# A change to a kernel

A Trainium2 kernel in raw Bass. Each change is traced through the code before it is run; then its result is given, and at the end why.

## The inputs

From the reference program:

~~~python
D_MODEL = 2048
BATCH = 1
SEQ = 256
DEPTH = 2
CHUNK = 64
EPS = 1e-6
D_MIX = D_MODEL
D_LRU = D_MIX // 2
LRU_BLOCKS = 16
LRU_BLOCK = D_LRU // LRU_BLOCKS
CONV_WIDTH = 4
LRU_C = 8.0
HEAD_DIM = 64
N_Q_HEADS = (D_MIX - D_LRU) // HEAD_DIM
N_KV_HEADS = 2
Q_PER_KV = N_Q_HEADS // N_KV_HEADS
Q_DIM = N_Q_HEADS * HEAD_DIM
KV_DIM = N_KV_HEADS * HEAD_DIM
IN_COLS = 2 * D_LRU + Q_DIM + 2 * KV_DIM
WINDOW = 128
WINDOW_CHUNKS = WINDOW // CHUNK
S5_GROUP = 16
S5_GROUPS = D_MODEL // S5_GROUP
S5_STATE = 64
D_FF = 4 * D_MODEL
N_EVEN = (DEPTH + 1) // 2
N_ODD = DEPTH // 2
NEG_INF = -1e30
kernel_name = "hybrid_rglru_swa_sink_s5_trunk"
~~~

The reference program's inputs, by name, type and shape:

~~~text
x: float32 [1, 256, 2048]
mix_norm_e: float32 [1, 2048]
w_in_e: float32 [1, 2048, 3328]
conv_w: float32 [1, 4, 1024]
conv_b: float32 [1, 1024]
lru_wa: float32 [1, 16, 64, 64]
lru_ba: float32 [1, 1024]
lru_wx: float32 [1, 16, 64, 64]
lru_bx: float32 [1, 1024]
lru_lambda: float32 [1, 1024]
q_gain: float32 [1, 64]
k_gain: float32 [1, 64]
sinks: float32 [1, 16]
w_out_e: float32 [1, 2048, 2048]
mix_norm_o: float32 [1, 2048]
s5_lam_re: float32 [1, 128, 64]
s5_lam_im: float32 [1, 128, 64]
s5_log_step: float32 [1, 128]
s5_b_re: float32 [1, 128, 64, 16]
s5_b_im: float32 [1, 128, 64, 16]
s5_c_re: float32 [1, 128, 16, 64]
s5_c_im: float32 [1, 128, 16, 64]
s5_d: float32 [1, 2048]
w_glu: float32 [1, 2048, 4096]
ffn_norm: float32 [2, 2048]
w_up: float32 [2, 2048, 8192]
w_down: float32 [2, 8192, 2048]
~~~

## The kernel

This version passes the check below. Parts that the changes do not touch are left out, as marked.

~~~python
from contextlib import ExitStack, contextmanager
import math
import concourse.bass as bass
from concourse import mybir
F32 = mybir.dt.float32
F32R = mybir.dt.float32r
ACT = mybir.ActivationFunctionType
ALU = mybir.AluOpType
AX = mybir.AxisListType
P = 128
D = 2048
L = 256
KC = D // P
EPS = 1e-6
DL = D // 2
LC = DL // P
# ... lines 17 to 26 left out
NU = KC // UK
# ... lines 28 to 44 left out
P_GT = P_XB + 4
P_OUT = P_GT + 4
P_MLP0 = P_OUT + 8
# ... lines 48 to 51 left out
GATE0 = ATT0 + 2 * LC
G_MIX0, G_MIX1, G_FF0, G_FF1, C_D, C_CW, C_CB = 0, 16, 32, 48, 64, 80, 112
# ... lines 54 to 58 left out
    def __init__(self, sem, value=0):
        self.sem, self.start, self.count, self.seen = sem, value, 0, 0
# ... lines 61 to 86 left out
def trunk_kernel(nc, x, mix_norm_e, w_in_e, conv_w, conv_b, lru_wa, lru_ba, lru_wx, lru_bx, lru_lambda,
# ... lines 88 to 91 left out
    with ctx:
        def sb(name, shape, dt=F32, on=ctx):
            return on.enter_context(nc.sbuf_tensor(name, shape, dt))
        def sem(name):
            return ctx.enter_context(nc.semaphore(name))
# ... lines 97 to 103 left out
        with ExitStack() as o:
            xc = sb("xc", [P, LC, L], on=o)
            lr = sb("lr", [P, LC, L], on=o)
# ... lines 107 to 111 left out
        A2 = sb("A2", [P, KC, 2 * L], F32R)
# ... lines 113 to 137 left out
        with ExitStack() as o:
            lt = sb("lt", [P, LC, L], on=o)
# ... lines 140 to 144 left out
        gT = sb("gT", [P, LC, L])
        wax = sb("wax", [P, 2, LC, P])
        with ExitStack() as o:
            la = sb("la", [P, LC, L], on=o)
# ... lines 149 to 153 left out
        cross = sb("cross", [P, 2, 2, L])
# ... lines 155 to 205 left out
        pair_read = sem("pair_read")
# ... lines 207 to 214 left out
        rms_var = sem("rms_var")
        rms_root = sem("rms_root")
        par_t = sem("par_t")
        par_ready = sem("par_ready")
        xt_done = sem("xt_done")
        dve_seq = sem("dve_seq")
        pool_seq = sem("pool_seq")
        s5_exp = sem("s5_exp")
        s5_arg = sem("s5_arg")
        s5_small = sem("s5_small")
        lru_sp = sem("lru_sp")
        xb_ready = sem("xb_ready")
        g_ready = sem("g_ready")
        conv_done = sem("conv_done")
# ... lines 229 to 234 stand in the diff
        lru_h = sem("lru_h")
        lru_y = sem("lru_y")
        qk_sq = sem("qk_sq")
        qk_sum = sem("qk_sum")
        qk_var = sem("qk_var")
        qk_root = sem("qk_root")
        qk_norm = sem("qk_norm")
        qk_wide = sem("qk_wide")
        q_normed = sem("q_normed")
        kd_ready = sem("kd_ready")
        v_t = sem("v_t")
        v_ready = sem("v_ready")
        scored = sem("scored")
        maxed = sem("maxed")
# ... lines 249 to 286 left out
        def steps_of(c):
            return slice(TPC * c, TPC * c + TPC)
# ... lines 289 to 307 left out
                .to_broadcast([P, TPC, 2, NC4])
        def sin_of(c):
            return slot[:, c % NSLOT, S_SIN:S_ALL].rearrange("p (t k n) -> p t k n", t=TPC, k=2)
        root18 = pb[0:NH, 0].rearrange("p n q -> p (n q)")[:, 0:L]
        def out_unit(u):
            return (u // 2, 2 + u % 2) if u < 8 else (u % 4, (u - 8) // 4)
        def out_banks(p):
            b = 2 * ((P_OUT + p) % 2)
            return ps[:, b:b + 2, :] if p < 2 else px[:, 2 * (p - 2):2 * (p - 2) + 2, :]
        def squares_of(j, c):
            return pt[:, j % 2].rearrange("p n q -> p (n q)")[:, c * L:c * L + L]
        def wide_root(half):
            return px[:, half // 2, (half % 2) * L:(half % 2) * L + L]
        def out_before(j):
            return {6: range(5), 7: range(5, 6), 8: range(6, 8)}[j]
# ... lines 323 to 329 stand in the diff
            for j in range(first):
                body(j, j % 2)
            mid = (n_pairs - first - last) // 2
            if mid:
                with trips(eng, mid, *per_pair) as i:
                    body(i * 2 + first, 0)
                    body(i * 2 + (first + 1), 1)
            for j in range(n_pairs - last, n_pairs):
                body(j, j % 2)
        @block.sync
        def _(sp):
            def load_pair(g, wide, row0, col0, turn=0):
                for s in range(NU):
                    if not (isinstance(g, int) and g == 0):
                        sp.wait_ge(lo_split, (g - 1) * NU + (s + 1))
                    src = wide[bass.ds(row0 + (s + turn) % NU * UK * P, UK * P), bass.ds(col0, TW)]
# ... lines 346 to 373 left out
            for k, w in enumerate((lru_wa, lru_wx)):
                for h in range(2):
                    half = slice(64 * h, 64 * h + 64)
# ... lines 377 to 381 left out
            for u in range(4 * NU):
                p, s = out_unit(u)
                sp.wait_ge(lo_split, P_OUT * NU + u - NU + 1)
                src = w_out[s * UK * P:(s + 1) * UK * P, p * TW:(p + 1) * TW]
                sp.dma_start(raw[:, u % NU], src.rearrange("(c p) n -> p c n", p=P)).then_inc(landed[u % NU], 16)
            for j in range(4, 8):
                load_pair(P_OUT + j, w_out, 0, j * TW)
# ... lines 389 to 441 left out
        def _(pe):
# ... lines 443 to 456 left out
            def first_unit(u):
                s, h = divmod(u, 2)
                pe.wait_ge(lo_split, u + 1)
                pe.wait_ge(a1_ready, 2 * (s + 1))
                for t in range(2):
                    for c in range(UK):
                        k = s * UK + c
                        cols = slice(t * P, t * P + P)
                        wide = lambda: mm(ps[:, 2 * h + t, :], Wh[:, u % NU, c, cols], A1[:, k, :],
                                          start=(k == 0), stop=(k == KC - 1))
                        half = lambda: mm(ps[:, 2 * h + t, 0:L], Wl[:, u % NU, c, cols], A1[:, k, 0:L],
                                          start=False, stop=False)
                        if k == KC - 1:
                            half()
                            last = wide()
                        else:
# ... lines 473 to 481 stand in the diff
                    if ready is not None:
                        pe.wait_ge(ready, base + per_unit * (s + 1))
                    for t in range(2):
                        for c in range(UK):
                            n = s * UK + c
                            k = (n + turn * UK) % KC
                            cols = slice(t * P, t * P + P)
                            wide = lambda: mm(ps[:, b + t, :], Wh[:, s, c, cols], A[:, k, :],
                                              start=(n == 0), stop=(n == KC - 1))
                            half = lambda: mm(ps[:, b + t, 0:L], Wl[:, s, c, cols], A[:, k, 0:L],
                                              start=False, stop=False)
                            if n == KC - 1:
                                half()
                                last = wide()
                            else:
                                wide()
                                last = half()
                    last.then_inc(unit_done, 1)
                    if beside:
                        beside(s)
# ... lines 502 to 505 left out
            def phase(g0, n, A, **ready):
                def body(j, d):
                    pair(j + g0, (g0 + d) % 2, A, **ready)
                double_pairs(pe, n, body)
# ... lines 510 to 549 left out
            pair(2, 0, A1)
            head_sums(0)
            head_sums(1)
            for g in range(3, P_XB):
                pair(g, g % 2, A1)
# ... lines 555 to 563 left out
            def scores(i):
# ... lines 565 to 569 left out
                for n in range(NCH):
                    for h in range(2):
                        half = slice(64 * h, 64 * h + 64)
# ... lines 573 to 606 left out
            def beside(n):
                if n == SLOT_SUM:
                    head_sums(4)
                    values()
                if n == SLOT_WIDE:
                    pe.wait_ge(qk_norm, 1)
                    pe.wait_ge(zeroed, 2)
                    pe.wait_ge(v_ready, 1)
                    widen(LC, 7)
                    for i in range(LC - 1):
                        last = widen(i, i)
                    last.then_inc(qk_wide, 1)
                if n == SLOT_Q:
                    pe.wait_ge(kd_ready, 1)
                    widen(LC - 1, 7).then_inc(qk_wide, 1)
                i, odd = divmod(n - ATT0, 2)
                if not odd and 0 <= i < LC:
                    scores(i)
                if not odd and 0 <= i - 2 < LC:
                    transpose_probs(i - 2)
                if odd and 0 <= i - 2 < LC:
                    weigh_values(i - 2)
                if 0 <= n - GATE0 < LC:
                    gates(n - GATE0)
            for g in range(P_XB, P_OUT):
                pair(g, g % 2, A1, beside=lambda s: beside((g - P_XB) * NU + s))
            for u in range(4 * NU):
                p, s = out_unit(u)
                if u == 0:
                    pe.wait_ge(pair_read, P_OUT - 1)
                if u == 2:
                    pe.wait_ge(pair_read, P_OUT)
# ... lines 639 to 641 left out
                    pe.wait_ge(p_copied, LC)
                pe.wait_ge(lo_split, P_OUT * NU + u + 1)
                pe.wait_ge(a2_ready, {2: 4, 3: 8, 0: 12, 1: 16}[s])
                for t in range(2):
                    for c in range(UK):
                        k = s * UK + c
                        cols = slice(t * P, t * P + P)
                        start, stop = (s, c) == (2, 0), (s, c) == (1, UK - 1)
                        wide = lambda: mm(out_banks(p)[:, t, :], Wh[:, u % NU, c, cols], A2[:, k, :], start=start, stop=stop)
                        half = lambda: mm(out_banks(p)[:, t, 0:L], Wl[:, u % NU, c, cols], A2[:, k, 0:L],
                                          start=False, stop=False)
                        if stop:
                            half()
                            last = wide()
                        else:
# ... lines 657 to 663 stand in the diff
                if c >= 1:
                    pe.wait_ge(ct_ready, c)
                for k in range(2):
                    for g in range(2):
                        last = mm(ct_bank()[64 * g:64 * g + 64, k, :], craw[:, k, c, :], identg[:, g], start=True, stop=True)
                last.then_inc(ct_mm, 1)
            def s5_b_rows(c):
                pe.wait_ge(bp_ready, c + 1)
                if c >= 1:
                    pe.wait_ge(win_ready, c)
                for t in range(TPC):
                    for k in range(2):
                        for g in range(2):
                            own = slice(64 * g, 64 * g + 64)
                            n = (2 * t + k) * HD
# ... lines 679 to 681 left out
            def s5_kernels(c):
# ... lines 683 to 685 left out
                for t in range(TPC):
                    for k in range(2):
                        for g in range(2):
                            own = slice(64 * g, 64 * g + 64)
# ... lines 690 to 699 left out
            def mlp(g0, a1_at, a1_unit, a2_at, norm, last_hook=None, hook=None):
                def up(j, d, q=0, quarter0=True):
                    pair(q * 16 + j + g0, (g0 + d) % 2, A1, a1_ready, a1_at, a1_unit)
                    if quarter0 and isinstance(j, int) and j == 0:
                        channel_sum(norm)
                def down(j, d, q=0):
                    pair(q * 16 + j + (g0 + 8), (g0 + d) % 2, A2, a2_ready, q * 8 + a2_at, 2)
# ... lines 707 to 714 left out
                else:
                    double_pairs(pe, 8, up, first=2)
                    double_pairs(pe, 8, down)
                    with pe.Fori(1, QTR - 1) as q:
                        double_pairs(pe, 8, lambda j, d: up(j, d, q, False))
                        double_pairs(pe, 8, lambda j, d: down(j, d, q))
                double_pairs(pe, 8, lambda j, d: up(j, d, QTR - 1, False))
                def last_down(j, d):
                    if last_hook and isinstance(j, int):
                        last_hook(j)
                    down(j, d, QTR - 1)
                double_pairs(pe, 8, last_down, last=2 if last_hook else 0)
            mlp(P_MLP0, 8, 2, 16, 2, hook=prepare)
            def s5_in(c):
# ... lines 729 to 732 left out
                for t in range(TPC):
                    for k in range(2):
                        for g in range(2):
                            own = slice(64 * g, 64 * g + 64)
# ... lines 737 to 740 left out
            def s5_out(c):
                pe.wait_ge(s5_p, c + 1)
                if c >= 1:
                    pe.wait_ge(s5_ge, c)
                direct = slot[:, c % NSLOT, S_DIR:S_COS].rearrange("p (t n) -> p t n", t=TPC)
                for t in range(TPC):
                    for g in range(2):
                        own = slice(64 * g, 64 * g + 64)
                        mm(y_bank()[own, t, :], direct[own, t], us2[own, c % 4, t, :], start=True, stop=False)
                    for k, w, m in ((0, 0, 0), (0, 1, 1), (1, 1, 0), (1, 0, 1)):
                        for g in range(2):
                            own = slice(64 * g, 64 * g + 64)
                            n = S_OUT + (2 * t + k) * HD
                            last = mm(y_bank()[own, t, :], slot[own, c % NSLOT, n:n + HD], pp[own, c % 2, w, t, m, 0:NC4],
                                      start=False, stop=((k, m) == (1, 1)))
                last.then_inc(s5_y, 1)
            channel_sum(3)
            pe.wait_ge(rms_var, 3)
            def glu_piece(n):
                u, t = divmod(n, 2)
                s, d = glu_unit(u)
                if n == 0:
                    pe.wait_ge(pair_read, P_GLU)
# ... lines 764 to 766 left out
                for c in range(UK):
                    k = s * UK + c
                    cols = slice(t * P, t * P + P)
                    wide = lambda: mm(ps[:, 2 * d + t, :], Wh[:, u % NU, c, cols], A2[:, k, :],
                                      start=(k == 0), stop=(k == KC - 1))
                    half = lambda: mm(ps[:, 2 * d + t, 0:L], Wl[:, u % NU, c, cols], A2[:, k, 0:L],
                                      start=False, stop=False)
                    if k == KC - 1:
                        half()
                        last = wide()
                    else:
                        wide()
                        last = half()
                if t == 1:
                    last.then_inc(unit_done, 1)
# ... lines 782 to 790 stand in the diff
            s5_out(KC - 1)
            for n in range(9, 4 * NU):
                glu_piece(n)
            phase(P_GLU + 2, 14, A2)
            def frames_major(i):
                pe.wait_ge(x_final, 73 + i)
                if i >= 2:
                    pe.wait_ge(out_c, i - 1)
                for a in range(2):
                    for c in range(2):
                        last = nc.tensor.transpose(px[:, i % 2, (2 * a + c) * P:(2 * a + c + 1) * P],
                                                   xT[:, 2 * i + c, a * P:a * P + P], ident[:, :])
                last.then_inc(out_t, 1)
            def finished(j):
                for i in out_before(j):
# ... lines 806 to 809 left out
        def _(act):
# ... lines 811 to 819 left out
            def split(g, s):
                act.wait_ge(landed[s], (g + 1) * 16)
                if not (isinstance(g, int) and g == 0):
                    act.wait_ge(unit_done, (g - 1) * NU + (s + 1))
                fn(Wh[:, s], raw[:, s], ACT.Copy).then_inc(hi_split, 1)
            def cross_terms(d, banks=None):
                banks = ps[:, 2 * d:2 * d + 2, :] if banks is None else banks
                fn(cross[:, d], banks[:, :, L:2 * L], ACT.Copy).then_inc(crossed, 1)
            def pair(g, d, nxt=True, before=None, beside=None):
                if nxt:
                    for s in range(NU):
                        split(g + 1, s)
                        if beside:
                            beside(s)
                if before:
                    before()
                act.wait_ge(unit_done, (g + 1) * NU)
                cross_terms(d)
# ... lines 838 to 841 left out
            def operand_from_x(j, col):
                xf.wait(act)
                for c in range(2):
                    last = fn(A1[:, bass.ds(j * 2 + c, 1), 0:L], xT[:, bass.ds(j * 2 + c, 1), :], ACT.Copy,
                              scale=gain(j * 2 + (col + c)))
                hi.inc(last)
            act.wait_ge(gain_ready, 1)
            for i in range(KC // 2):
# ... lines 850 to 855 left out
                if i % 2 == 1:
                    for u in (i - 1, i):
                        split(u // NU, u % NU)
            for a in range(2):
                if a:
                    act.wait_ge(x_squares, a)
                fn(la.rearrange("p c t -> p (c t)"), xin[:, a, :], ACT.Square, accum_out=xsq[:, a:a + 1]).then_inc(x_squares, 1)
            split(2, 0)
            split(2, 1)
            act.wait_ge(unit_done, 2 * NU - 1)
            cross_terms(0)
            split(2, 2)
            act.wait_ge(unit_done, 2 * NU)
            cross_terms(1)
            split(2, 3)
# ... lines 871 to 873 left out
            pair(2, 0)
# ... lines 875 to 880 left out
            pair(3, 1)
            pair(4, 0)
# ... lines 883 to 898 left out
            def attended(i):
# ... lines 900 to 902 left out
                hi.inc(fn(A2[:, LC + i, 0:L], px[:, 3, 0:L], ACT.Copy))
            def gate_tanh(c):
                act.wait_ge(gates_sg, c + 1)
                fn(lt[:, c], lr[:, c], ACT.Tanh, scale=ls[:, 4, c:c + 1])
            def gates(c):
                act.wait_ge(gates_mm, c + 1)
                fn(lr[:, c], px[:, c % 2, 0:L], ACT.Sigmoid, bias=pcol2[:, C_BA + c:C_BA + c + 1])
                fn(li[:, c], px[:, c % 2, L:2 * L], ACT.Sigmoid, bias=pcol2[:, C_BX + c:C_BX + c + 1])\
                    .then_inc(gates_sg, 1)
            def beside(n):
                if n == SLOT_ROOT:
                    act.wait_ge(qk_var, 1)
                    fn(root18[:, :], nv[0:NH, :], ACT.Sqrt).then_inc(qk_root, 1)
                if n == SLOT_Q:
                    act.wait_ge(kd_ready, 1)
                    act.dma_start(kd[64:P, 0, :], kvT[0:64, 0, :]).then_inc(kd_loaded, 16)
                    act.dma_start(kd[0:64, 1, :], kvT[64:P, 0, :]).then_inc(kd_loaded, 16)
                i, odd = divmod(n - ATT0, 2)
                if odd and 0 <= i < LC:
                    softmax_exp(i)
                if not odd and 0 <= i - 2 < LC:
                    copy_probs(i - 2)
                if odd and 0 <= i - 2 < LC:
                    attended(i - 2)
                if 0 <= n - GATE0 < LC:
                    if n == GATE0:
                        act.wait_ge(lru_sp, 1)
                    else:
                        gate_tanh(n - GATE0 - 1)
# ... lines 932 to 937 stand in the diff
                pair(g, g % 2, beside=lambda s: beside((g - P_XB) * NU + s))
            def out_split(u):
                split(P_OUT + u // NU, u % NU)
            def decay_root(h):
                act.wait_ge(lru_m2, h + 1)
                fn(lt[:, 4 * h:4 * h + 4], lt[:, 4 * h:4 * h + 4], ACT.Sqrt).then_inc(lru_m, 1)
            def lru_high(h):
                act.wait_ge(lru_u, LC)
                for c in range(4 * h, 4 * h + 4):
                    act.wait_ge(lru_y, c + 1)
                    hi.inc(fn(A2[:, c, 0:L], gT[:, c], ACT.Copy))
            out_split(4)
            decay_root(0)
            out_split(5)
            decay_root(1)
            out_split(6)
            act.wait_ge(g_ready, 4)
            for c in range(0, LC, 4):
                fn(gT[:, c:c + 4], gT[:, c:c + 4], ACT.Gelu_apprx_tanh).then_inc(lru_h, 1)
            out_split(7)
# ... lines 958 to 971 stand in the diff
            double_pairs(act, 4, out_pair, (hi, 2), (xf, 2))
            def store_frames(j):
                for i in out_before(j):
                    act.wait_ge(out_t, i + 1)
                    fn(xin.rearrange("p a (i d) -> p a i d", i=8)[:, :, i, :],
                       px[:, i % 2, :].rearrange("p (a d) -> p a d", a=2), ACT.Copy).then_inc(out_c, 1)
            def mlp(g0, final, hook=None, last_hook=None):
                def up(j, d, q=0, quarter0=True, beside=None):
                    pair(q * 16 + j + g0, (g0 + d) % 2, beside=beside,
                         before=rms if quarter0 and isinstance(j, int) and j == 0 else None)
                    hid.wait(act)
                    c = (g0 + d) % 2
                    hi.inc(fn(A2[:, bass.ds(j * 2, 2), 0:L], cross[:, c], ACT.Copy))
                def down(j, d, q=0, nxt=True, beside=None):
                    pair(q * 16 + j + (g0 + 8), (g0 + d) % 2, nxt=nxt, beside=beside)
                if hook:
                    for q in range(QTR - 1):
                        for j in range(8):
                            up(j, j % 2, q, q == 0, beside=lambda s: hook(q * 16 + j, s))
                        for j in range(8):
                            down(j, j % 2, q, beside=lambda s: hook(q * 16 + 8 + j, s))
                else:
                    double_pairs(act, 8, up, (hi, 2), (hid, 2), first=2)
                    double_pairs(act, 8, down)
                    with trips(act, QTR - 2, (hi, 8), (hid, 8)) as q:
                        double_pairs(act, 8, lambda j, d: up(j, d, q + 1, False), (hi, 2), (hid, 2))
                        double_pairs(act, 8, lambda j, d: down(j, d, q + 1))
                double_pairs(act, 8, lambda j, d: up(j, d, QTR - 1, False), (hi, 2), (hid, 2))
                xf.skip(8 * (QTR - 1))
                if not final:
                    for j in range(8):
                        down(j, j % 2, QTR - 1, beside=lambda s: last_hook(j, s))
                    last_hook(8, 2)
                else:
                    def last_down(j, d):
                        if isinstance(j, int):
                            store_frames(j)
                        down(j, d, QTR - 1, nxt=not (isinstance(j, int) and j == 7))
                    double_pairs(act, 8, last_down, last=2)
# ... lines 1011 to 1058 left out
            def s5_high(c):
                act.wait_ge(y_loaded[c % 3], 16 * (c // 3 + 1))
                fn(A2[:, c, 0:L], yt[:, c % 3, :], ACT.Copy).then_inc(s5_hi, 1)
# ... lines 1062 to 1064 left out
            for c in range(KC):
# ... lines 1066 to 1070 left out
                if c in (9, 11, 13):
                    split(P_GLU + 1, (c - 9) // 2)
            s5_high(KC - 3)
            split(P_GLU + 1, 3)
# ... lines 1075 to 1077 left out
            def glu_gate(j, c):
                act.wait_ge(pair_read, j + (P_GLU + 1))
                gate.inc(fn(cross[:, c], cross[:, c], ACT.Sigmoid))
# ... lines 1081 to 1085 left out
            def glu(j, d):
                c = (P_GLU + d) % 2
                pair(j + P_GLU, c)
                if d == 1:
                    glu_gate(j, c)
            split(P_GLU + 2, 0)
            split(P_GLU + 2, 1)
            act.wait_ge(unit_done, (P_GLU + 2) * NU - 1)
            cross_terms(P_GLU % 2)
            split(P_GLU + 2, 2)
            act.wait_ge(unit_done, (P_GLU + 2) * NU)
            cross_terms((P_GLU + 1) % 2)
            split(P_GLU + 2, 3)
# ... lines 1099 to 1104 left out
        def _(dve):
            tt, ts, stt = nc.vector.tensor_tensor, nc.vector.tensor_scalar, nc.vector.scalar_tensor_tensor
# ... lines 1107 to 1111 left out
            def link(ins):
                seq.inc(ins)
                seq.again(dve)
            def split(g, s):
                dve.wait_ge(hi_split, g * NU + (s + 1))
                tt(Wl[:, s], raw[:, s], Wh[:, s].bitcast(F32), ALU.subtract).then_inc(lo_split, 1)
# ... lines 1118 to 1133 left out
            for i in range(KC // 2):
# ... lines 1135 to 1137 left out
                for c in range(2):
                    k = 2 * i + c
                    last = stt(A1[:, k, L:2 * L], src[:, c], gain(G_MIX0 + k), A1[:, k, 0:L].bitcast(F32),
                               ALU.mult, ALU.subtract)
                last.then_inc(a1_ready, 1)
                if i % 2 == 1:
                    for u in (i - 1, i):
                        split(u // NU, u % NU)
            def inv_root(v, r, w, done=None):
# ... lines 1147 to 1150 left out
                if done is None:
# ... lines 1152 to 1159 left out
            rs2 = rs[:, :].unsqueeze(1).to_broadcast([P, 2, L])
            def pair(g, d, nxt=True, before=None, beside=None, dest=None):
                if nxt:
                    for s in range(NU):
                        split(g + 1, s)
                        if beside:
                            beside(s)
                if before:
                    before()
                evict(g, d, dest)
            def evict(g, d, dest=None, banks=None):
                dve.wait_ge(crossed, g + 1)
                banks = ps[:, 2 * d:2 * d + 2, :] if banks is None else banks
                tt(cross[:, d] if dest is None else dest, banks[:, :, 0:L], cross[:, d], ALU.add).then_inc(pair_read, 1)
                dve.wait_ge(pair_read, g + 1)
            def projection(g, d, dest, **kw):
                pair(g, d, **kw)
                link(tt(dest, cross[:, d], rs2, ALU.mult))
            def residual(j, d):
                xs = xT[:, bass.ds(j * 2, 2), :]
                tt(xs, xs, cross[:, d], ALU.add).then_inc(x_final, 1)
            def operand_from_x(j, col):
                hi.wait(dve)
                for c in range(2):
                    k = bass.ds(j + c, 1)
                    last = stt(A1[:, k, L:2 * L], xT[:, k, :], gain(j + (col + c)), A1[:, k, 0:L].bitcast(F32),
                               ALU.mult, ALU.subtract)
                last.then_inc(a1_ready, 1)
# ... lines 1188 to 1193 left out
            def s5_arguments(part):
                if part == 0:
# ... lines 1196 to 1200 left out
                    for out_, turn in ((s2, 0.0), (c2, 0.25)):
                        link(ts(tmp, hb, TWO_PI_INV, turn, ALU.mult, ALU.add))
                        link(ts(tmp, tmp, MAGIC, None, ALU.add))
                        link(ts(tmp, tmp, -MAGIC, None, ALU.add))
                        link(stt(out_, tmp, -PI_HI, hb, ALU.mult, ALU.add))
                        link(stt(out_, tmp, -PI_MID, out_, ALU.mult, ALU.add))
                        link(stt(out_, tmp, -PI_LO, out_, ALU.mult, ALU.add))
                        link(ts(out_, out_, 2.0 * math.pi * turn, None, ALU.add))
# ... lines 1209 to 1212 left out
            def softplus(part):
# ... lines 1214 to 1222 left out
                if part == 1:
                    link(tt(S[4], S[4], S[2], ALU.mult))
                    link(ts(S[5], pcol2[:, C_LAM:C_LAM + LC], -1.0, 0.0, ALU.mult, ALU.max))
                    link(stt(S[4], S[4], 2.0, S[5], ALU.mult, ALU.add))
                    link(ts(S[4], S[4], LRU_C, None, ALU.mult))
                    ts(S[5], S[4], -1.0, None, ALU.mult).then_inc(lru_sp, 1)
            def s5_coefficients(part):
# ... lines 1230 to 1237 left out
                if part == 1:
                    link(ts(em1, ea, -1.0, None, ALU.add))
                    link(stt(t1, t1, 2.0, em1, ALU.mult, ALU.subtract))
# ... lines 1241 to 1253 left out
                if part == 3:
                    link(stt(rot1[:, 1, :], sinb, 2.0, cosb, ALU.mult, ALU.mult))
                    link(tt(rot4[:, 0, :], rot1[:, 1, :], rot1[:, 1, :], ALU.mult))
                    link(ts(rot4[:, 0, :], rot4[:, 0, :], -2.0, 1.0, ALU.mult, ALU.add))
                    link(stt(rot4[:, 1, :], rot1[:, 1, :], 2.0, rot1[:, 0, :], ALU.mult, ALU.mult))
# ... lines 1259 to 1287 left out
            split(2, 0)
            split(2, 1)
            evict(0, 0, qT[:, 0:2])
            parameters()
            split(2, 2)
            evict(1, 1, qT[:, 2:4])
            split(2, 3)
# ... lines 1295 to 1298 left out
            projection(2, 0, qT[:, 4:6, :], beside=s5_arguments)
# ... lines 1300 to 1302 left out
            projection(P_KV, 0, kvT[:, :, :], beside=s5_coefficients)
# ... lines 1304 to 1320 left out
            def attended(i):
                hi.wait(dve)
                tt(A2[:, LC + i, L:2 * L], px[:, 3, 0:L], A2[:, LC + i, 0:L].bitcast(F32), ALU.subtract)\
                    .then_inc(a2_ready, 1)
            def normed(i, half):
                return stt(qT[:, i], qT[:, i], pcol2[:, C_QG:C_QG + 1], wide_root(half), ALU.mult, ALU.mult)
            def beside(n):
                if n < 2:
                    s5_coefficients(4 + n)
                if n in (7, 9):
                    softplus((n - 7) // 2)
                if n == SLOT_SUM:
                    dve.wait_ge(qk_sum, 5)
                    ts(nv[0:NH, :], px[0:NH, 3, L:2 * L], 1.0 / HD, EPS, ALU.mult, ALU.add).then_inc(qk_var, 1)
                    dve.wait_ge(v_t, 1)
                    nc.vector.tensor_copy(vw[:, :, :], px[:, 2, 0:3 * P].rearrange("p (w n) -> p w n", w=3))\
                        .then_inc(v_ready, 1)
                if n == SLOT_INV:
                    dve.wait_ge(qk_root, 1)
                    inv_root(nv[0:NH, :], root18[:, :], nw[0:NH, :], done=qk_norm)
                if n == SLOT_WIDE:
                    dve.wait_ge(qk_wide, 1)
                    link(stt(kvT[:, 0], kvT[:, 0], pcol2[:, C_KG:C_KG + 1], wide_root(7), ALU.mult, ALU.mult))
                    normed(LC - 2, LC - 2)
                    nc.vector.tensor_copy(kd[0:64, 0, :], kvT[0:64, 0, :])
                    nc.vector.tensor_copy(kd[64:P, 1, :], kvT[64:P, 0, :]).then_inc(kd_ready, 1)
                    normed(0, 0)
                    normed(1, 1).then_inc(q_normed, 1)
                    for i in range(2, 4):
                        last = normed(i, i)
                    last.then_inc(q_normed, 1)
                if n == SLOT_Q:
                    for i in range(4, LC - 2):
                        normed(i, i)
                if n == SLOT_Q + 1:
                    dve.wait_ge(qk_wide, 2)
                    normed(LC - 1, 7).then_inc(q_normed, 1)
                i, odd = divmod(n - ATT0, 2)
                if not odd and 0 <= i < LC:
                    softmax_max(i)
                if odd and 0 <= i - 1 < LC:
# ... lines 1362 to 1380 stand in the diff
                dve.wait_ge(lru_u, 4 * h + 4)
                link(tt(li[:, c], li[:, c], lt[:, c], ALU.mult))
            def lru_scan(h):
                for k in range(4 * h, 4 * h + 4):
                    last = nc.vector.tensor_tensor_scan(la[:, k], lr[:, k], li[:, k], 0.0, ALU.mult, ALU.add)
                link(last)
            def lru_gated(h):
                dve.wait_ge(lru_h, h + 1)
                for k in range(4 * h, 4 * h + 4):
                    tt(gT[:, k], gT[:, k], la[:, k], ALU.mult).then_inc(lru_y, 1)
            def lru_low(h):
# ... lines 1392 to 1419 stand in the diff
                residual(j + 4, c)
                operand_from_x(j * 2 + 8, G_FF0)
            double_pairs(dve, 4, out_pair, (hi, 2))
            def mlp(g0, final, hook=None):
                def up(j, d, q=0, quarter0=True, beside=None):
                    c = (g0 + d) % 2
                    pair(q * 16 + j + g0, c, beside=beside,
                         before=rms if quarter0 and isinstance(j, int) and j == 0 else None)
                    link(tt(cross[:, c], cross[:, c], rs2, ALU.mult))
                    stt(cross[:, c], cross[:, c], 0.0, cross[:, c], ALU.max, ALU.mult).then_inc(hid_ready, 1)
                    hi.wait(dve)
                    k = bass.ds(j * 2, 2)
                    tt(A2[:, k, L:2 * L], cross[:, c], A2[:, k, 0:L].bitcast(F32), ALU.subtract).then_inc(a2_ready, 1)
                def down(j, d, q=0, nxt=True, beside=None):
                    c = (g0 + d) % 2
                    pair(q * 16 + j + (g0 + 8), c, nxt=nxt, beside=beside)
                    residual(j, c)
                if hook:
                    for q in range(QTR - 1):
                        for j in range(8):
                            up(j, j % 2, q, q == 0, beside=lambda s: hook(q * 16 + j, s))
                        for j in range(8):
                            down(j, j % 2, q, beside=lambda s: hook(q * 16 + 8 + j, s))
                else:
                    double_pairs(dve, 8, up, (hi, 2), (seq, 2), first=2)
                    double_pairs(dve, 8, down)
                    with trips(dve, QTR - 2, (hi, 8), (seq, 8)) as q:
                        double_pairs(dve, 8, lambda j, d: up(j, d, q + 1, False), (hi, 2), (seq, 2))
                        double_pairs(dve, 8, lambda j, d: down(j, d, q + 1))
                double_pairs(dve, 8, lambda j, d: up(j, d, QTR - 1, False), (hi, 2), (seq, 2))
                double_pairs(dve, 8, lambda j, d: down(j, d, QTR - 1,
                                                       nxt=not (final and isinstance(j, int) and j == 7)), last=2)
# ... lines 1452 to 1459 left out
            for j in range(CT):
# ... lines 1461 to 1463 left out
                else:
                    last = stt(rss[:, :], frames, jm[:, j:j + 1], rss[:, :], ALU.mult, ALU.add)
# ... lines 1466 to 1488 left out
            for c in range(KC):
                if c in (11, 13, 15):
                    split(P_GLU + 1, (c - 11) // 2)
# ... lines 1492 to 1494 left out
            split(P_GLU + 1, 3)
            def glu_gate(j, c):
                gate.wait(dve)
                link(tt(cross[:, c], cross[:, c], cross[:, 1 - c], ALU.mult))
                xs = xT[:, bass.ds(j - 1, 2), :].rearrange("p c (n i) -> p c i n", i=CT)
                tt(xs, xs, cross[:, c].rearrange("p c (i n) -> p c i n", i=CT), ALU.add).then_inc(x_final, 1)
                operand_from_x(j - 1, G_FF1)
            def glu(j, d):
                c = (P_GLU + d) % 2
                pair(j + P_GLU, c)
                if d == 1:
                    glu_gate(j, c)
            split(P_GLU + 2, 0)
            split(P_GLU + 2, 1)
            evict(P_GLU, P_GLU % 2)
            split(P_GLU + 2, 2)
            evict(P_GLU + 1, (P_GLU + 1) % 2)
            split(P_GLU + 2, 3)
# ... lines 1513 to 1518 left out
        def _(pool):
# ... lines 1520 to 1522 left out
            def link(ins):
                seq.inc(ins)
                seq.again(pool)
# ... lines 1526 to 1530 left out
            nc.gpsimd.affine_select(out=ident[:, :], in_=ident[:, :], compare_op=ALU.not_equal, fill=1.0, base=0,
# ... lines 1532 to 1538 left out
            rows(G_FF0, ffn_norm[0], KC)
# ... lines 1540 to 1568 left out
            for j in range(4):
                c = slice(2 * j, 2 * j + 2)
                pool.wait_ge(xb_ready, j + 1)
                def column(k):
                    return pcol[:, k + 2 * j:k + 2 * j + 2].unsqueeze(2).to_broadcast([P, 2, L])
                link(tt(xc[:, c], xb[:, c, 0:L], column(C_CW), ALU.mult))
                for k in range(1, 4):
                    link(tt(sq[:, :, :], xb[:, c, k:k + L], column(C_CW + k * LC), ALU.mult))
                    link(tt(xc[:, c], xc[:, c], sq[:, :, :], ALU.add))
                tt(xc[:, c], xc[:, c], column(C_CB), ALU.add).then_inc(conv_done, 1)
            def norm_squares(count, skip):
                pool.wait_ge(rms_sum, count - 1)
                xf.skip(skip)
                zero_squares()
                with trips(pool, KC // 2, (xf, 1), (seq, 1), (sqd, 1)) as i:
                    xf.wait(pool)
                    add_squares(xT[:, bass.ds(i * 2, 2), :])
# ... lines 1586 to 1591 stand in the diff
                pool.dma_start(braw[:, k], s5_b[0].rearrange("(j g) p h -> (g p) j h", g=2)).then_inc(bc_loaded, 16)
            for k, s5_c in enumerate((s5_c_re, s5_c_im)):
                pool.dma_start(craw[:, k], s5_c[0].rearrange("g h p -> (g h) p").rearrange("(c p) n -> p c n", p=P))\
                    .then_inc(bc_loaded, 16)
            pool.wait_ge(d_zero, 1)
            pool.dma_start(dcol[CT - 1::CT, :], s5_d[0].rearrange("(t q) -> q t", q=2 * SH), allow_slow_non_contiguous=True)\
                .then_inc(d_loaded, 16)
            nc.gpsimd.memset(stg[:, :, S_DIR:S_COS], 0.0).then_inc(d_zero, 1)
            norm_squares(2, 0)
            def product(out_re, out_im, a, b):
                shape = lambda n: t4[:, n, 0:TPC].rearrange("p t h j -> p (t h j)")[:, 0:NT]
                link(tt(shape(0), a[0], b[0], ALU.mult))
                link(tt(shape(1), a[1], b[1], ALU.mult))
                link(tt(shape(2), a[0], b[1], ALU.mult))
                link(tt(shape(3), a[1], b[0], ALU.mult))
# ... lines 1607 to 1725 left out
            def s5_low(c):
                pool.wait_ge(s5_hi, c + 1)
                tt(A2[:, c, L:2 * L], yt[:, c % 3, :], A2[:, c, 0:L].bitcast(F32), ALU.subtract).then_inc(a2_ready, 1)
# ... lines 1729 to 1762 left out
~~~

## The check

Each version is built for the chip and then run in the instruction-level simulator with its race detector on. The run must end, and the outputs must be finite and agree with the reference within bounds. A version can fail by a data race, a semaphore race, a deadlock, NaN or inf, wrong values, a read of memory that it has not written, or a refusal by the build. The simulator fills memory that was never written with NaN and refuses most reads of bytes that still belong to an earlier tile.

## Change 1, to the kernel above

~~~diff
--- before.py
+++ after.py
@@ -229,6 +229,7 @@
         gates_mm = sem("gates_mm")
         gates_sg = sem("gates_sg")
         lru_u = sem("lru_u")
+        lru_sq = sem("lru_sq")
         lru_a = sem("lru_a")
         lru_m2 = sem("lru_m2")
         lru_m = sem("lru_m")
@@ -323,7 +324,7 @@
         def sum_bank(n):
             return px[:, 0 if n == 3 else 3, 0:L]
         def prepared_at(c):
-            return 2 + 43 * c // 15
+            return 4 + 41 * c // 15
         def gain(col):
             return pcol[:, bass.ds(col, 1)]
         def double_pairs(eng, n_pairs, body, *per_pair, first=0, last=0):
@@ -473,9 +474,11 @@
                             wide()
                             last = half()
                 last.then_inc(unit_done, 1)
-            def pair(g, d, A, ready=None, base=0, per_unit=0, turn=0, beside=None):
+            def pair(g, d, A, ready=None, base=0, per_unit=0, turn=0, beside=None, freed=None):
                 b = 2 * d
-                if not (isinstance(g, int) and g < 2):
+                if freed is not None:
+                    pe.wait_ge(pair_read, freed)
+                elif not (isinstance(g, int) and g < 2):
                     pe.wait_ge(pair_read, g - 1)
                 for s in range(NU):
                     pe.wait_ge(lo_split, g * NU + (s + 1))
@@ -657,7 +660,8 @@
                             wide()
                             last = half()
                 last.then_inc(unit_done, 1)
-            double_pairs(pe, 4, lambda j, d: pair(j + (P_OUT + 4), (P_OUT + d) % 2, A2))
+            for j in range(4):
+                pair(P_OUT + 4 + j, (P_OUT + j) % 2, A2, freed=P_OUT + 1 + j if j < 2 else None)
             def s5_c_columns(c):
                 if c == 0:
                     pe.wait_ge(bc_loaded, 64)
@@ -782,9 +786,9 @@
             s5_in(0)
             s5_in(1)
             for c in range(1, KC):
-                s5_out(c - 1)
                 if c + 1 < KC:
                     s5_in(c + 1)
+                s5_out(c - 1)
                 if c >= 8:
                     glu_piece(c - 8)
             glu_piece(8)
@@ -932,6 +936,7 @@
                     gates(n - GATE0)
                 if n == GATE0 + LC:
                     gate_tanh(LC - 1)
+                if n == GATE0 + LC + 1:
                     for c in range(LC):
                         fn(lr[:, c], lr[:, c], ACT.Exp, scale=ls[:, 5, c:c + 1]).then_inc(lru_a, 1)
             for g in range(P_XB, P_OUT):
@@ -958,14 +963,17 @@
             lru_high(0)
             out_split(8)
             out_split(9)
+            out_split(10)
             lru_high(1)
-            for u in range(10, 16):
+            for u in range(11, 16):
                 out_split(u)
             for p in range(4):
                 out_split(16 + p)
                 act.wait_ge(unit_done, P_OUT * NU + 13 + p)
                 cross_terms((P_OUT + p) % 2, out_banks(p))
-                operand_from_x(p, G_FF0)
+                if p >= 1:
+                    operand_from_x(p - 1, G_FF0)
+            operand_from_x(3, G_FF0)
             def out_pair(j, d):
                 pair(j + (P_OUT + 4), (P_OUT + d) % 2)
                 operand_from_x(j + 4, G_FF0)
@@ -1362,19 +1370,25 @@
                     softmax_norm(i - 1)
                 if odd and 0 <= i - 2 < LC:
                     attended(i - 2)
-                if n == GATE0 + LC + 1:
-                    for c in range(0, LC, 4):
-                        h = slice(c, c + 4)
-                        dve.wait_ge(lru_a, c + 4)
-                        link(tt(la[:, h], lr[:, h], lr[:, h], ALU.mult))
-                        stt(lt[:, h], la[:, h], 1.0, lt[:, h], ALU.add, ALU.mult).then_inc(lru_m2, 1)
             for g in range(P_XB, P_OUT):
                 j = g - P_XB
                 dest = xb[:, 2 * j:2 * j + 2, 3:3 + L] if j < 4 else gT[:, 2 * j - 8:2 * j - 6, :]
-                pair(g, g % 2, beside=lambda s: beside(j * NU + s))
-                tt(dest, cross[:, g % 2], rs2, ALU.mult).then_inc(xb_ready if j < 4 else g_ready, 1)
+                if g < P_OUT - 1:
+                    pair(g, g % 2, beside=lambda s: beside(j * NU + s))
+                    tt(dest, cross[:, g % 2], rs2, ALU.mult).then_inc(xb_ready if j < 4 else g_ready, 1)
+            for s in range(NU):
+                split(P_OUT, s)
+                beside(7 * NU + s)
             def out_split(u):
                 split(P_OUT + u // NU, u % NU)
+            def last_gate():
+                g = P_OUT - 1
+                evict(g, g % 2)
+                tt(gT[:, LC - 2:LC, :], cross[:, g % 2], rs2, ALU.mult).then_inc(g_ready, 1)
+            def decay_gain(h):
+                c = slice(4 * h, 4 * h + 4)
+                dve.wait_ge(lru_sq, h + 1)
+                stt(lt[:, c], la[:, c], 1.0, lt[:, c], ALU.add, ALU.mult).then_inc(lru_m2, 1)
             def lru_input(h):
                 c = slice(4 * h, 4 * h + 4)
                 dve.wait_ge(lru_m, h + 1)
@@ -1392,28 +1406,34 @@
                 for c in range(4 * h, 4 * h + 4):
                     hi.wait(dve)
                     tt(A2[:, c, L:2 * L], gT[:, c], A2[:, c, 0:L].bitcast(F32), ALU.subtract).then_inc(a2_ready, 1)
+            last_gate()
+            decay_gain(0)
             out_split(4)
+            decay_gain(1)
             out_split(5)
             lru_input(0)
+            out_split(6)
             lru_scan(0)
-            out_split(6)
+            out_split(7)
             lru_gated(0)
+            lru_low(0)
+            out_split(8)
             lru_input(1)
-            out_split(7)
-            lru_low(0)
+            out_split(9)
             lru_scan(1)
-            out_split(8)
+            out_split(10)
             lru_gated(1)
-            out_split(9)
             lru_low(1)
-            for u in range(10, 16):
+            for u in range(11, 16):
                 out_split(u)
             for p in range(4):
                 out_split(16 + p)
                 c = (P_OUT + p) % 2
                 evict(P_OUT + p, c, banks=out_banks(p))
                 residual(p, c)
-                operand_from_x(p * 2, G_FF0)
+                if p >= 1:
+                    operand_from_x(p * 2 - 2, G_FF0)
+            operand_from_x(6, G_FF0)
             def out_pair(j, d):
                 c = (P_OUT + d) % 2
                 pair(j + (P_OUT + 4), c)
@@ -1586,6 +1606,9 @@
             for c in range(LC):
                 pool.wait_ge(gates_sg, c + 1)
                 tt(li[:, c], li[:, c], xc[:, c], ALU.mult).then_inc(lru_u, 1)
+            for c in range(0, LC, 4):
+                pool.wait_ge(lru_a, c + 4)
+                tt(la[:, c:c + 4], lr[:, c:c + 4], lr[:, c:c + 4], ALU.mult).then_inc(lru_sq, 1)
             pool.wait_ge(a2_ready, KC)
             nc.gpsimd.memset(dcol[:, :], 0.0).then_inc(d_zero, 1)
             for k, s5_b in enumerate((s5_b_re, s5_b_im)):
~~~

### Trace

1. The diff, hunk by hunk.
 - New semaphore `lru_sq`.
 - `prepared_at(c)` becomes `4 + 41*c//15`.
 - PE `pair` gains `freed`. Pairs P_OUT+4..+7 are unrolled, and j=0,1 wait `pair_read` P_OUT+1+j.
 - PE S5 loop: `s5_in(c+1)` moves ahead of `s5_out(c-1)`.
 - ACT: the `Exp` on `lr` moves one slot later. `out_split(10)` goes before `lru_high(1)`. `operand_from_x` lags one pair.
 - DVE: the square of `lr` into `la` leaves. `decay_gain`, `last_gate`, a new order of splits and LRU steps, and a lagged operand come in.
 - Pool: `la = lr*lr`, with an increment of `lru_sq`.

2. `prepared_at`. Old values: 2,4,7,10,13,16,19,22,24,27,30,33,36,39,42,45. New values: 4,6,9,12,14,17,20,23,25,28,31,34,36,39,42,45. The last is 45 in both, and the smallest gap is 2 in both. The hook slots are `q*16+j`, plus 8 for `down`, so 45 is within the reach it had. The lines of the hooks are left out; nothing printed depends on the value 2.

3. `freed`: are the banks free? `out_banks(0)` is the `ps` pair of parity P_OUT%2, `out_banks(1)` is the other `ps` pair, and p=2,3 are in `px`. `evict(P_OUT)` raises `pair_read` to P_OUT+1 and `evict(P_OUT+1)` raises it to P_OUT+2. Those are exactly the waits of j=0 and j=1. ACT's read of the same banks (`cross_terms`) precedes each evict by `dve.wait_ge(crossed, g + 1)`. j=2 waits for g-1 = P_OUT+5, which is the evict of P_OUT+4 in the same banks; j=3 likewise. `channel_sum` uses px bank 3, and its call follows `pair(P_OUT+8)`, which waits `pair_read` P_OUT+7, beyond `evict(P_OUT+3)`. This closes.

4. Weights for these pairs: j=0 waits `lo_split` (P_OUT+4)*NU+s+1, the split of unit 16+s. DVE issues split 16, then `evict(P_OUT)`. That evict needs `crossed`, and ACT needs `unit_done` P_OUT*NU+13, which is unit u=12 (p=0, s=1). No step there waits on PE pair P_OUT+4. No cycle.

5. `cross` reuse with the lagged operand on ACT. p=0 writes `cross[P_OUT%2]` and p=1 the other. The earlier readers are the `gT` multiplies, and ACT passed `act.wait_ge(g_ready, 4)` before them. At p=1, after `cross_terms`, `operand_from_x(0)` waits for residual 0, so p=2's write follows the read of that buffer. At p=2 `operand_from_x(1)` waits for residual 1, before p=3's write. `operand_from_x(2)` and `(3)` precede `out_pair`. Every overwrite is covered.

6. The DVE side: p=1 runs split 17, evict, residual(1), `operand_from_x(0)`, which waits `hi`. ACT's matching increment follows its `cross_terms` of p=1, which needs only unit 13. DVE's arguments are 0,2,4,6, against ACT's 0,1,2,3; DVE uses `j + c` directly where ACT uses `j*2 + c`. The columns match. `hi.wait` also proves residual p-1 landed, because ACT waited on `x_final` first.

7. Slots. The old DVE block ran at GATE0+LC+1 within `j*NU+s` ≤ 31, so the ACT `Exp` at that slot does run. `gate_tanh(7)` is still one slot before it and reads `lr[:, 7]` before `Exp` overwrites it.

8. The Pool square. `pool.wait_ge(lru_a, c + 4)` with c=0,4 gives 4 and 8, which are the completed exps of each half. Pool writes `la[0:4]`, then `la[4:8]`. Both operands are fp32 in SBUF, legal for GpSimd, and each core reads its own partitions. DVE `decay_gain(h)` waits `lru_sq` h+1, then reads `la` and `lt`. `lt` comes from the ACT tanh, before the exps on ACT and so before `lru_a`. DVE's scan reads `lr` through the same chain.

9. Does an older DVE user of `la`'s bytes now race with Pool? Lines 149 to 153 are left out, so sharing cannot be listed. DVE's early parameter work (`s5_coefficients` in slots 0 and 1, `softplus` in 7 and 9) precedes `lru_sp`, and ACT waits `lru_sp` at GATE0 before its tanh and exps. That chain orders it before Pool. ACT's own `Square` into `la` precedes its exps. The scan of half 0 writes `la[0:4]` after DVE waited `lru_sq`, and Pool's second write is to `la[4:8]`, disjoint. `decay_gain(1)` precedes `lru_scan(1)`.

10. Pool progress: the added waits need ACT exps, which need gates and tanh and stand behind ACT's splits of P_OUT. Pool then waits `a2_ready` KC, which comes after DVE's `lru_low(1)`. DVE needs `lru_sq` 2, already given before that wait. No cycle.

11. `last_gate`: DVE performs four splits of P_OUT with `beside(28..31)`, then evict of P_OUT-1, the old order within `pair`. It writes `gT[:, 6:8]`, equal to old `2*7-8`. `g_ready` reaches 4. PE unit 2's `pair_read` P_OUT is met by this evict, whose units do not depend on out units.

12. ACT order: s4, root0, s5, root1, s6, gelu, s7, high0, s8, s9, s10, high1, s11. DVE order: gain0, s4, gain1, s5, input0, s6, scan0, s7, gated0, low0, s8, input1, s9, scan1, s10, gated1, low1, s11.
 - root0 needs gain0, and root1 needs gain1, which follows DVE s4; ACT s4 is earlier.
 - high0 needs gated0, which follows s7 on DVE; ACT issued s7 and gelu before it.
 - low0 needs high0, then s8 follows on both.
 - gated1 follows DVE s10, and ACT s10 is now ahead of high1. Without that move this would lock.
 - ACT s10 needs `unit_done` P_OUT*NU+7, unit u=6, whose `a2_ready` threshold is 4, met by `attended`. s11 needs u=7 (threshold 8). s12 needs u=8, threshold 12, after low0.
 The `hi` order is high0, high1, operands on both sides. No deadlock.

13. `s5_in(c+1)` before `s5_out(c-1)`. Could it lose an order? The old `s5_out(c-1)` waited `s5_p` c first, so bank reuse by `s5_in(c+1)` might have leaned on it; lines 729 to 732 with its own waits are left out. Could it lock? At c=1 it runs `s5_in(2)` before `s5_out(0)`. `us2` has four entries, so entry (c+1)%4 last held c-3, whose `s5_out` was issued earlier. `pp` has two, but `pp` of c+1 is needed only after `s5_in(c+1)`. `slot` depends on NSLOT, also left out; a depth of 2 whose refill waits for the output would lock, 3 would not. At c=15 no `s5_in` runs, and `s5_out(14)`, then `s5_out(15)`, follow. Printed lines show no fault.

14. Weighing: the rewritten LRU and out-projection schedule closes everywhere. The riskiest new access is Pool's write of `la`, closed by `dve.wait_ge(lru_sq, h + 1)` and by `lru_a`. The residual doubt is the S5 reorder, whose guarding lines are not printed. The forecast is a pass, with a race or a lock in the S5 loop as the alternative.

Verdict before the run: it passes the check (chance of passing: 77 in 100).

### Result

The version passed the check. It also gave the right result on a Trainium2 chip.

## Why change 1 passed

A near version deadlocked:

~~~text
DeadlockException: Deadlock detected!
simulate(): machine quiescent with 22 timeline(s) still parked — deadlock:
  core 0 I-10317: parked on SemWait { wait: SyncWait { sync_type: semaphore, id: 171, ant_name: Some("lru_y"), wait_mode: sem_ge_imm, wait_value: Some(5), wait_reg: None }, receive_overhead_ns: 8 }
  core 0 I-13133: parked on SemWait { wait: SyncWait { sync_type: semaphore, id: 136, ant_name: Some("hi_split"), wait_mode: sem_ge_imm, wait_value: Some(63), wait_reg: None }, receive_overhead_ns: 7 }
[cut]
~~~

From that version to this one:

~~~diff
--- before.py
+++ after.py
@@ -964,6 +964,7 @@
             out_split(8)
             out_split(9)
+            out_split(10)
             lru_high(1)
-            for u in range(10, 16):
+            for u in range(11, 16):
                 out_split(u)
             for p in range(4):
~~~

The easiest place to break was the meeting of ACT and DVE in the out-projection.

DVE now runs `out_split(10)` before `lru_gated(1)`. Its `split` waits `hi_split` at `g * NU + (s + 1)`, a count that only ACT's split of the same unit supplies. ACT's `lru_high(1)` starts with c=4 and waits `lru_y` at `c + 1`, which is 5 and comes only from `lru_gated(1)`. ACT must therefore issue split 10 before `lru_high(1)`, and the added `out_split(10)` does so. It can finish: it needs unit 6 on PE, and PE runs its units in order. The `a2_ready` threshold is 4 for unit 6 and 8 for the odd units before it, and `attended` supplies 8.

The near version lacks that line. Its message shows one wait on `lru_y` for 5, likely ACT in `lru_high(1)`, and one on `hi_split` for 63, likely DVE in split 10. The latter fits `P_OUT * NU + 11` with `P_OUT * NU` equal to 52. Each engine sits in front of the increment that the other needs.

In the kernel before the change DVE ran `lru_gated(1)` after `out_split(8)`, so ACT's splits up to 9 were enough. The rule comes from the code: two in-order streams that feed each other must place each increment that the other needs for its reply before the wait for that reply.

The trace in hindsight. The forecast was right. Step 12 decided it: it lists both orders and says of ACT's split 10, "Without that move this would lock", which the near version confirms. Step 7 is false in "`gate_tanh(7)` is still one slot before it": before the change both stood under `n == GATE0 + LC`, and the gap of one slot is new. The other numbers recount correctly. Step 14 ranked Pool's write of `la` as the riskiest access, while the shown failure lies in the split order.

Steps 2, 9 and 13 rested on left-out lines. The pass settles, for the simulator, the sharing of `la` and the S5 reorder. The remark in step 13 about an `NSLOT` of 2 or 3 was a guess and is not run. The chip's right result is a separate observation.

To carry over. When a step that signals another engine moves behind one more split on DVE, check that ACT issues its matching split before its wait for that signal, and that this split needs nothing produced after the wait.
